# A change to a kernel

A Trainium2 kernel in raw Bass. Each change is traced through the code before it is run; then its result is given, and at the end why.

## The inputs

From the reference program:

~~~python
D_MODEL = 1024
BATCH = 1
SEQ = 256
DEPTH = 2
DEC_BATCH = 8
DEC_SEQ = 1
PAST_LEN = 2048
PAGE_SIZE = 128
N_AB_LAYERS = (DEPTH + 1) // 2
N_C_LAYERS = DEPTH // 2
CHUNK = 64
GLA_HEADS = 4
GLA_DK = D_MODEL // 2 // GLA_HEADS
GLA_DV = D_MODEL // GLA_HEADS
GLA_KEY = GLA_HEADS * GLA_DK
GLA_VAL = GLA_HEADS * GLA_DV
GLA_RANK = 16
GLA_NORMALIZER = 16.0
SSD_INNER = D_MODEL
SSD_HEADDIM = 64
SSD_HEADS = SSD_INNER // SSD_HEADDIM
SSD_STATE = 128
SSD_GROUPS = 2
SSD_CONV = 4
SSD_CONV_DIM = SSD_INNER + 2 * SSD_GROUPS * SSD_STATE
HG_EXPAND = 128
HG_HEADS = D_MODEL // HG_EXPAND
HG_F = HG_HEADS * HG_EXPAND
HG_I = D_MODEL
HG_DI = HG_I // HG_HEADS
N_EXPERTS = 16
N_GROUPS = 4
EXPERTS_PER_GROUP = N_EXPERTS // N_GROUPS
TOP_K = 2
D_FF_EXPERT = 512
ALPHA = (2 * DEPTH) ** 0.25
BETA = (8 * DEPTH) ** -0.25
EPS = 1e-5
AB_SPLITS = (GLA_KEY, GLA_KEY, GLA_VAL, GLA_VAL, GLA_RANK, SSD_INNER, SSD_CONV_DIM, SSD_HEADS)
AB_IN = sum(AB_SPLITS)
C_IN = sum(C_SPLITS)
~~~

The reference program's inputs, by name, type and shape:

~~~text
x_prompt: float32 [1, 256, 1024]
x_sample: float32 [8, 1, 1024]
state_gla: float32 [1, 8, 4, 128, 256]
state_ssd: float32 [1, 8, 16, 128, 64]
state_conv: float32 [1, 8, 3, 1536]
state_hgrn: float32 [1, 8, 8, 128, 128]
w_in_ab: float32 [1, 1024, 5664]
w_gk2: float32 [1, 16, 512]
b_gk2: float32 [1, 512]
gla_norm_w: float32 [1, 256]
conv_w: float32 [1, 4, 1536]
conv_b: float32 [1, 1536]
dt_bias: float32 [1, 16]
a_log: float32 [1, 16]
d_skip: float32 [1, 16]
ssd_norm_w: float32 [1, 1024]
w_out_ab: float32 [1, 2048, 1024]
w_in_c: float32 [1, 1024, 4096]
lower_bounds: float32 [2, 1024]
hg_norm_w: float32 [1, 128]
w_out_c: float32 [1, 1024, 1024]
router_w: float32 [1024, 16]
router_bias: float32 [16]
w_gate: float32 [2, 16, 1024, 512]
w_up: float32 [2, 16, 1024, 512]
w_down: float32 [2, 16, 512, 1024]
ln1_w: float32 [2, 1024]
ln1_b: float32 [2, 1024]
ln2_w: float32 [2, 1024]
ln2_b: float32 [2, 1024]
~~~

## The kernel

This version passes the check below. Parts that the changes do not touch are left out, as marked.

~~~python
from contextlib import ExitStack
import concourse.bass as bass
from concourse import mybir
F32 = mybir.dt.float32
ALU = mybir.AluOpType
ACT = mybir.ActivationFunctionType
AX = mybir.AxisListType.X
P = 128
D = 1024
DC = D // P
NP = 256
NB = 8
T = NP + NB
DEPTH = 2
ALPHA = (2 * DEPTH) ** 0.25
EPS = 1e-5
C = 64
NC = NP // C
# ... lines 19 to 29 left out
NORM_GLA, NORM_SSD, NORM_HG = 256, 512, 128
# ... lines 31 to 42 left out
Q0, K0, VV0, G0, Z0, XS0, B0, C0 = 0, 4, 8, 16, 24, 32, 40, 42
# ... lines 44 to 51 left out
AB_AHEAD, AB_GLA, AB_SSD = 6, 8, 32
HEAD_FEED = (4, 4, 4, 5, 4, 4, 4, 4, 4, 4, 4, 3)
HEAD_POINTS = (sum(HEAD_FEED[:4]), sum(HEAD_FEED[:7]), sum(HEAD_FEED))
AB_POINTS = [AB_GLA] + [(DC * AB_GLA + HEAD_POINTS[2] * h + at) // DC for h in range(4) for at in HEAD_POINTS]
# ... lines 56 to 63 left out
def trunk_program(nc, ins, outs):
# ... lines 65 to 67 left out
    with ExitStack() as ctx:
        def sb(name, shape, dt=F32):
            return ctx.enter_context(nc.sbuf_tensor(name, shape, dt))
        sems = {}
        def sem(name):
            if name not in sems:
                sems[name] = ctx.enter_context(nc.semaphore(name))
            return sems[name]
        bank = [ctx.enter_context(nc.psum_tensor(f"bank{i}", [P, 512], F32)) for i in range(8)]
        ring = sb("ring", [P, SLOTS, SLOT_W])
        xT = sb("xT", [P, DC, T])
        A = sb("A", [P, AB_CHUNKS, T])
        W = sb("W", [P, 10880])
        ident = sb("ident", [P, P])
        ones = sb("ones", [P, P])
# ... lines 83 to 102 left out
        eps_col = sb("eps_col", [P, 1])
        def area(base, *shape):
            n = 1
            for s in shape:
                n *= s
            assert base + n <= W.shape[1]
            v = W[:, base:base + n]
            if len(shape) == 2:
                v = v.rearrange("p (a b) -> p a b", a=shape[0])
            if len(shape) == 3:
                v = v.rearrange("p (a b c) -> p a b c", a=shape[0], b=shape[1])
            return v
# ... lines 115 to 123 left out
        AB_IN0, GLA_ST0, SSD_ST0, AB_OUT0, MOE0 = 0, 11, 13, 15, 19
# ... lines 125 to 139 left out
        C_IN0 = MOE0 + MOE_SLOTS
# ... lines 141 to 143 left out
        MOE1 = C_OUT0 + 2
        def c_in(g):
            return (C_IN0 if g < 4 else C_IN4 - 4) + g
        PLACE = [0, 1, 0, 1, 0, 1, 0, 1, 0, 1, 0, 2, 3, 4, 5, 2, 3, 1, 0]
# ... lines 148 to 154 stand in the diff
        NTH_HALF = [sum(IN_MOE[m] and PLACE[m] == PLACE[n] for m in range(n + 1)) for n in range(len(PLACE))]
        FILLED = ("first_filled", "slot_filled")
# ... lines 157 to 169 left out
        class Steps:
            def __init__(self, eng, name):
                self.eng, self.sem, self.n = eng, sem(name), 0
            def add(self, ins):
                ins.then_inc(self.sem, 1)
                self.n += 1
            def settle(self):
                self.eng.wait_ge(self.sem, self.n)
            def run(self, ins):
                self.add(ins)
                self.settle()
# ... lines 181 to 208 left out
        def _(sp):
# ... lines 210 to 231 left out
            def fill(n, src):
                if n in EXTRA_FREE:
                    name, value = EXTRA_FREE[n]
                    sp.wait_ge(sem(name), value)
                elif BEFORE[n] >= 0:
                    name, value = last_reader(BEFORE[n])
                    sp.wait_ge(sem(name), value)
                sp.dma_start(place_of(n), src).then_inc(sem(f"slot_filled{PLACE[n]}"), 16)
# ... lines 240 to 303 left out
        gkg = sb("gkg", [P, 4, T])
# ... lines 305 to 326 left out
        def head_area(h):
            b = 3072 * (h % 2)
            names = {}
            for i, n in enumerate(["G", "E1", "E2", "EL", "EG", "QD"]):
                names[n] = area(b + 256 * i, NP)
            names["ktm"] = area(b + 1536, NC, P)
            names["vtm"] = area(b + 2048, NC, 256)
            names["vdec"] = area(b + 1536, 256)[DR:DR + NB, :]
            names["kmask"] = area(b + 2048, NB, P)[DR:DR + NB, :, :]
            names["vdec_rows"] = area(b + 1536, 256)[DR:P, :]
            names["kmask_rows"] = area(b + 2048, NB, P)[DR:P, :, :]
# ... lines 338 to 344 stand in the diff
            n0, heads = (HG_ST0, 8) if layer else (GLA_ST0, 4)
# ... lines 346 to 353 stand in the diff
        def c_bank(m):
            return bank[1 + 6 * (m % 2)]
        def dec_update(b, dv):
            at = b * dv % 512
            return bank[6][:, at:at + dv]
# ... lines 359 to 362 left out
        def read_turned(layer, J):
            return bank[4][:, 256:256 + J * NB] if layer else bank[2][:, 400:400 + J * NB]
# ... lines 365 to 391 left out
        def _(pool):
# ... lines 393 to 426 left out
            def clear_rows():
                for h in range(2):
                    hb = head_area(h)
# ... lines 430 to 434 left out
            def store_prompt_state(layer, h, dv, dst_p):
                pool.wait_ge(sem("heads_states_ready"), 4 * layer + h + 1)
                pool.dma_start(dst_p[0, 0, h], ST[:, h % 2, NC - 1, 0:dv]).then_inc(
# ... lines 438 to 441 left out
            def gate_head_gla(h):
# ... lines 443 to 447 left out
                st.settle()
                for j in range(2):
# ... lines 450 to 456 stand in the diff
                st.settle()
                pool.sem_inc(sem("heads_gated"), 1)
            def gate_head_hg(h):
# ... lines 460 to 466 stand in the diff
            def gate_z(first, end):
                for c in range(Z0 + first, Z0 + end):
# ... lines 469 to 536 left out
                if h in (2, 4, 6):
                    gate_head_hg(h // 2 - 1)
# ... lines 539 to 545 stand in the diff
            stage_end(pool, 6)
            expert_start(1)
# ... lines 548 to 552 left out
        def _(pe):
# ... lines 554 to 589 left out
            def gated_heads(layer, nh, dv, qa, ka, va, v_ready, between, fill):
                H0, J = 4 * layer, dv // P
                per = 512 // dv
                F = NB // per
                F0 = 16 * layer
                def turn_v(h):
                    n = H0 + h
# ... lines 597 to 599 left out
                    for c in range(NC):
                        for j in range(J):
                            tr = pe.transpose(bank[c // per][0:C, (c % per) * dv + j * P:(c % per) * dv + (j + 1) * P],
# ... lines 603 to 610 stand in the diff
                    tr.then_inc(sem("heads_rows_turned"), 1)
                def scores(h):
                    hb, n = head_area(h), H0 + h
                    pe.wait_ge(sem("heads_prepared"), n + 1)
# ... lines 615 to 621 stand in the diff
                    mm.then_inc(sem("heads_scores_ready"), 1)
                    for c in range(NC):
                        s = slice(c * C, (c + 1) * C)
                        tr = pe.transpose(bank[3][0:C, c * P:(c + 1) * P], hb["EL"][:, s], ident[:, :])
                    tr.then_inc(sem("heads_k_turned"), 1)
                def update(h):
                    hb = head_area(h)
                    pe.wait_ge(sem("heads_kv_copied"), 3 * (H0 + h) + 3)
                    for c in range(NC):
                        mm = pe.matmul(bank[c // per][:, (c % per) * dv:(c % per + 1) * dv], hb["ktm"][0:C, c, :],
                                       hb["vtm"][0:C, c, 0:dv], start=True, stop=True)
                    mm.then_inc(sem("heads_updates_ready"), 1)
                def decode(h, q):
                    hb, n = head_area(h), H0 + h
                    if q == 0:
                        pe.wait_ge(sem("heads_kmask_ready"), n + 1)
                    for i in quarters(layer, q):
                        if i >= 1:
                            pe.wait_ge(sem("heads_dec_updated"), F0 + F * h + i)
                        for b in range(per * i, per * (i + 1)):
                            mm = pe.matmul(dec_update(b, dv), hb["kmask_rows"][:, b, :], hb["vdec_rows"][:, 0:dv],
                                           start=True, stop=True)
                        mm.then_inc(sem("heads_dec_update_ready"), 1)
                def outputs(h):
                    hb, n = head_area(h), H0 + h
# ... lines 647 to 662 stand in the diff
                        pe.wait_ge(sem("heads_kv_copied"), 3 * n + 6)
                    for i in range(NB // 4):
                        for q in range(4):
                            b = 4 * i + q
                            mm = pe.matmul(bank[3][32 * q:32 * q + 32, i * dv:(i + 1) * dv],
# ... lines 668 to 687 stand in the diff
                turn_rows(0)
                between()
                scores(0)
                update(0)
                for h in range(nh):
                    decode(h, 0)
                    fill(h, 0)
                    if h + 1 < nh:
                        turn_v(h + 1)
                    fill(h, 1)
# ... lines 698 to 704 stand in the diff
                    fill(h, 4)
                    decode(h, 2)
                    fill(h, 5)
                    if h + 1 < nh:
                        turn_rows(h + 1)
                    fill(h, 6)
                    decode(h, 3)
                    fill(h, 7)
                    outputs(h)
                    fill(h, 9)
# ... lines 715 to 723 stand in the diff
                for c in range(NCS):
                    s = slice(c * CS, (c + 1) * CS)
                    pe.transpose(t[:, 16 * c:16 * c + 16], dtT[:, 1, s], ident[0:16, 0:16])
                    pe.transpose(t[:, 32 + 16 * c:48 + 16 * c], dtT[:, 0, s], ident[0:16, 0:16])
                pe.transpose(t[0:NB, 64:80], dtT[:, 0, NP:T], ident[0:16, 0:16])
                for c in range(NCS):
                    pe.matmul(t[:, 80 + 16 * c:96 + 16 * c],
                              dtT[:, 1, (c + 1) * CS - 1:(c + 1) * CS].to_broadcast([16, P]), ident[0:16, 0:16],
                              start=True, stop=True)
                for b in range(NB):
                    mm = pe.matmul(t[:, 112 + 16 * b:128 + 16 * b],
                                   dtT[:, 2, NP + b:NP + b + 1].to_broadcast([16, P]), ident[0:16, 0:16],
# ... lines 736 to 744 left out
            for g in range(2):
# ... lines 746 to 770 left out
                def square_sums(of):
                    pe.wait_ge(sem("ssd_squared"), of + 1)
# ... lines 773 to 843 left out
            def out_part(m, part):
                slot_ready(pe, AB_OUT0 + m // 2)
                w = slot(AB_OUT0 + m // 2, 16)
                for c in part:
                    src = A[:, (VV0 + c) if c < 8 else (XS0 + c - 8), :]
                    if c >= 8:
                        pe.wait_ge(sem("ssd_finished"), c - 7)
                    mm = pe.matmul(out_bank(m)[:, 0:T], w[:, c, (m % 2) * P:(m % 2 + 1) * P], src,
                                   start=(c == 0), stop=(c == 15))
# ... lines 853 to 859 stand in the diff
            out_part(2, gla_half)
# ... lines 861 to 898 left out
            def experts(n0, layer):
# ... lines 900 to 906 left out
                def turn_tokens(i):
                    b, c0 = i // 2, 4 * (i % 2)
                    for c in range(c0, c0 + 4):
                        tr = pe.transpose(bank[4 + i][:, (c % 4) * P:(c % 4 + 1) * P],
                                          xT[:, c, b * P:(b + 1) * P], ident[:, :])
                    tr.then_inc(sem("xtm_turned"), 1)
# ... lines 913 to 961 left out
                def turn_hidden(p):
                    pe.wait_ge(sem("moe_hidden"), p + 2)
                    for f in range(4):
                        tr = pe.transpose(bank[0][:, f * P:(f + 1) * P], hid[:, f * P:(f + 1) * P], ident[:, :])
                    tr.then_inc(sem("moe_turned"), 1)
# ... lines 967 to 989 left out
                def turn_weights(q0):
                    for q in range(q0, q0 + 4):
# ... lines 992 to 996 left out
                        pe.transpose(bank[4 + q % 4][:, NP:T], WS2[0:NB, 2 * q:2 * q + 2, :].rearrange("p e s -> p (e s)"),
                                     ident[0:NB, 0:NB]).then_inc(sem("pt_turned"), 1)
# ... lines 999 to 1025 left out
                with pe.If(flag > 0):
                    pe.wait_ge(sem("over_gates"), 3 * layer + 1)
                    for b in range(2):
                        tr = pe.transpose(bank[7][0:16, b * P:(b + 1) * P], rt[:, 6, b, :], ident[:, :])
                    tr.then_inc(sem("over_gates"), 1)
# ... lines 1031 to 1102 left out
                project_c(m)
            gated_heads(1, 8, 128, lambda h: A[:, h, :], lambda h: A[:, 32 + h, :], lambda h, j: A[:, VAL0 + h, :],
# ... lines 1105 to 1111 stand in the diff
            experts(MOE1, 1)
            norm_squares(3)
            pe.sem_inc(sem("stage_ended"), 1)
        @block.scalar
        def _(act):
# ... lines 1117 to 1124 left out
            def exps(layer, h):
                hb, n = head_area(h), 4 * layer + h
# ... lines 1127 to 1131 left out
                act.activation(hb["E1"], hb["E1"], ACT.Exp).then_inc(sem("heads_exps"), 1)
                act.wait_ge(sem("heads_exps"), n + 1)
            def small_exp():
                act.wait_ge(sem("small_loaded"), 48)
                act.activation(small[:, 2:3], small[:, 1:2], ACT.Exp).then_inc(sem("a_exp"), 1)
            def bound_tanh():
                act.wait_ge(sem("lb_steps"), 2)
                act.activation(lbc[:, 0, :], lbc[:, 2, :], ACT.Tanh, scale=0.5).then_inc(sem("lb_steps"), 1)
            def gate_logs(out, z, n):
# ... lines 1141 to 1143 left out
                act.activation(out, out, ACT.Ln, bias=1.0).then_inc(sem("gates_ln"), 1)
            def dt_exp():
                act.wait_ge(sem("dt_steps"), 1)
                act.activation(dtT[:, 2, :], dtT[:, 1, :], ACT.Exp).then_inc(sem("dt_steps"), 1)
            def take_ab(m):
                c = AB_ORDER[m]
                act.wait_ge(sem("in0_ready"), m + 1)
                if c in GATED:
                    i = GATED.index(c)
                    if i >= 12:
                        act.wait_ge(sem("z_gated"), i - 11)
                    elif i >= 8:
                        act.wait_ge(sem("heads_gated"), (i - 8) // 2 + 1)
                    act.activation(gate_tanh(c), ab_bank(m)[:, 0:T], ACT.Tanh, scale=0.5).then_inc(sem("in0_tanh"), 1)
                act.copy(A[:, c, :], ab_bank(m)[:, 0:T]).then_inc(sem("in0_copied"), 1)
            def conv_tanh(point):
                for c in CONV_FILLS[point]:
                    i = CONV.index(c)
                    act.wait_ge(sem("conv_done"), i + 1)
                    act.activation(A[:, c, :], conv_acc(c), ACT.Tanh).then_inc(sem("conv_tanh"), 1)
            def fill_ab(h, i):
                for m in range(AB_POINTS[3 * h + i], AB_POINTS[3 * h + i + 1]):
# ... lines 1166 to 1171 stand in the diff
            take_ab(1)
            gate_logs(dtT[:, 1, :], dtT[:, 0, :], 1)
            take_ab(2)
            dt_exp()
            take_ab(3)
            exps(0, 0)
# ... lines 1178 to 1184 stand in the diff
                    hb = head_area(h)
                    act.wait_ge(sem("heads_v_turned"), (H0 + h) + 1)
                    for i in range(NC // per):
                        act.copy(hb["vtm"][0:C, per * i:per * (i + 1), 0:dv],
                                 bank[i][0:C, :].rearrange("p (c v) -> p c v", v=dv)).then_inc(sem("heads_kv_copied"), 1)
                    if per == NC:
                        act.sem_inc(sem("heads_kv_copied"), 1)
                def copy_k(h):
                    hb = head_area(h)
                    act.wait_ge(sem("heads_k_turned"), (H0 + h) + 1)
# ... lines 1195 to 1205 stand in the diff
                copy_v(0)
                between()
                copy_k(0)
                for h in range(nh):
# ... lines 1210 to 1231 stand in the diff
                st.add(act.copy(s_tm[:, :, :], t[:, 0:64].rearrange("p (a h) -> p a h", h=16)))
                st.add(act.copy(s_dd[0:NB, :], t[0:NB, 64:80]))
                st.add(act.copy(s_el[:, :, :], t[:, 80:112].rearrange("p (a h) -> p a h", h=16)))
                st.add(act.copy(s_egd[:, :, :], t[:, 112:240].rearrange("p (a h) -> p a h", h=16)))
                st.settle()
# ... lines 1237 to 1243 stand in the diff
            st.add(act.activation(s_w[:, :, :], s_w[:, :, :], ACT.Exp))
            st.add(act.activation(s_el[:, :, :], s_el[:, :, :], ACT.Exp))
            st.settle()
            act.sem_inc(sem("w_steps"), 1)
            for g in range(2):
                act.wait_ge(sem("ssd_turned"), g + 1)
                st.add(act.copy(s_bdec[0:NB, :], bank[7][0:NB, 0:P]))
                st.add(act.copy(s_btm[:, :, :], bank[4][:, 256:512].rearrange("p (c k) -> p c k", k=P)))
                st.settle()
                act.sem_inc(sem("ssd_btm_copied"), 1)
                m0 = AB_SSD + 6 * g
# ... lines 1255 to 1262 stand in the diff
                        e = s_E[:, c, 2 * pr:2 * pr + 2, :]
                        st.add(act.activation(e, e, ACT.Exp))
                    if pr in (0, 2):
                        take_ab(m0 + 1 + pr // 2)
                st.settle()
                act.sem_inc(sem("ssd_exps"), 1)
                take_ab(m0 + 3)
                take_ab(m0 + 4)
                act.wait_ge(sem("ssd_update_ready"), 2 * g + 1)
                st.run(act.copy(s_S[:, 0, :], bank[7][:, :]))
                act.sem_inc(sem("ssd_state0"), 1)
                act.wait_ge(sem("eg_steps"), 2 * g + 1)
                st.run(act.copy(s_eg[:, :], bank[5][:, :]))
                act.sem_inc(sem("eg_steps"), 1)
                for i in range(2):
                    act.wait_ge(sem("ssd_reads_ready"), 2 * g + i + 1)
                    act.copy(s_read[:, i, :], bank[5 + 2 * i][:, :]).then_inc(sem("ssd_reads_copied"), 1)
# ... lines 1280 to 1282 left out
                st.run(act.activation(s_sq[:, :, :], A[:, XS0 + 4 * g:XS0 + 4 * g + 4, :], ACT.Square,
                                      scale=NORM_SSD ** -0.5))
# ... lines 1285 to 1290 left out
            def norm_part(k, bcol, after):
                act.preload_act_table_set("natural_log_exp_and_others")
                for c in range(DC):
                    act.wait_ge(sem("norm_centered"), DC * k + c + 1)
                    act.activation(lnsq[:, c, :], xT[:, c, :], ACT.Square, scale=D ** -0.5).then_inc(
# ... lines 1296 to 1298 left out
                act.activation(lnr[:, :], lnr[:, :], ACT.Exp, scale=-0.5).then_inc(sem("norm_roots"), 1)
# ... lines 1300 to 1306 left out
            def experts(layer):
                E0 = E_N * layer
                act.wait_ge(sem("moe_logits"), 3 * layer + 1)
                act.copy(logits4, bank[2][:, 0:T]).then_inc(sem("moe_logits"), 1)
# ... lines 1311 to 1316 left out
                for i in range(4):
                    act.wait_ge(sem("xtm_turned"), 4 * layer + i + 1)
                    act.copy(xtm[:, i // 2, (i % 2) * 512:(i % 2 + 1) * 512], bank[4 + i][:, :]).then_inc(
# ... lines 1320 to 1327 left out
                def turned(p):
                    act.wait_ge(sem("moe_turned"), p + 1)
                    act.copy(hT, bank[0][:, :]).then_inc(sem("hT_copied"), 1)
                def copies(pair, p):
# ... lines 1332 to 1335 left out
                    act.copy(Y[:, 0:512], bank[4][:, :]).then_inc(sem("y_copied0"), 1)
                def weights_turned(q0):
                    for q in range(q0, q0 + 4):
                        act.wait_ge(sem("pt_turned"), 8 * layer + q + 1)
                        act.copy(PT[:, q, :], bank[4 + q % 4][:, 0:T]).then_inc(sem("pt_copied"), 1)
# ... lines 1341 to 1352 left out
                with act.If(flag > 0):
                    with act.Fori(0, E_N) as e:
# ... lines 1355 to 1357 left out
                        act.copy(ogb, bank[6][:, 0:NP]).then_inc(sem("over_sel"), 1)
# ... lines 1359 to 1371 left out
            def forget_logs():
                act.wait_ge(sem("hg_steps"), 1)
                act.activation(A[:, 8:16, :], A[:, 8:16, :], ACT.Ln).then_inc(sem("hg_steps"), 1)
            def take_c(m):
                c = C_ORDER[m]
                func, scale = ((ACT.Silu, 1.0), (ACT.Tanh, 0.5), (ACT.Copy, 1.0), (ACT.Silu, 1.0))[c // 8]
                act.wait_ge(sem("in1_ready"), m + 1)
                act.activation(A[:, c, :], c_bank(m)[:, 0:T], func, scale=scale).then_inc(sem("in1_copied"), 1)
# ... lines 1380 to 1392 stand in the diff
            experts(1)
# ... lines 1394 to 1396 left out
        def _(dve):
# ... lines 1398 to 1401 left out
            dve.tensor_reduce(quarter[:, :], ident[:, :].rearrange("p (q e) -> p e q", q=4)[:, 0:E_N, :], AX, ALU.add
# ... lines 1403 to 1444 left out
            def conv_silu(c):
                dve.wait_ge(sem("conv_tanh"), CONV.index(c) + 1)
# ... lines 1447 to 1455 left out
            def fill_ab(h, i):
# ... lines 1457 to 1460 left out
            def gated_heads(layer, nh, dv, qa, ka, ga, oa, scale, q_ready, fill):
                H0, J = 4 * layer, dv // P
# ... lines 1463 to 1466 left out
                def prep(h):
                    hb = head_area(h)
# ... lines 1469 to 1475 left out
                def prods(h):
                    hb = head_area(h)
                    dve.wait_ge(sem("heads_exps"), (H0 + h) + 1)
# ... lines 1479 to 1483 left out
                    st.add(dve.scalar_tensor_tensor(hb["QD"], q[:, 0:NP], scale, hb["EG"], ALU.mult, ALU.mult))
                    st.settle()
                    dve.sem_inc(sem("heads_prepared"), 1)
                def decode_rows(h):
                    hb, n = head_area(h), H0 + h
# ... lines 1489 to 1496 left out
                    dve.sem_inc(sem("heads_kmask_ready"), 1)
                def mask(h):
                    dve.wait_ge(sem("heads_scores_ready"), (H0 + h) + 1)
# ... lines 1500 to 1503 left out
                def states(h):
                    hb, n = head_area(h), H0 + h
# ... lines 1506 to 1508 left out
                    for c in range(NC):
                        u = bank[c // per][:, (c % per) * dv:(c % per + 1) * dv]
                        if c == 0:
                            st.run(dve.tensor_copy(ST[:, h % 2, 0, 0:dv], u))
                        else:
                            st.run(dve.scalar_tensor_tensor(ST[:, h % 2, c, 0:dv], ST[:, h % 2, c - 1, 0:dv],
                                                            hb["EG"][:, (c + 1) * C - 1:(c + 1) * C], u, ALU.mult, ALU.add))
                    dve.sem_inc(sem("heads_states_ready"), 1)
                def decode(h, q):
                    if h == 0 and q % 2 == 0:
                        slot_ready(dve, (HG_ST0 if layer else GLA_ST0) + q // 2)
                    for i in quarters(layer, q):
                        dve.wait_ge(sem("heads_dec_update_ready"), F0 + F * h + i + 1)
                        for b in range(per * i, per * (i + 1)):
                            s = decode_state(layer, h, b)
# ... lines 1524 to 1543 stand in the diff
                mask(0)
                decode_rows(0)
                dve.wait_ge(sem("dec_exps"), layer + 1)
                states(0)
                for h in range(nh):
                    decode(h, 0)
                    if h + 1 < nh:
# ... lines 1551 to 1557 stand in the diff
                    decode(h, 2)
                    if h + 1 < nh:
                        decode_rows(h + 1)
                    if h + 2 < nh:
# ... lines 1562 to 1590 stand in the diff
            st.run(dve.tensor_tensor(s_w[:, :, :], s_el[:, :, :], s_tm[:, 0:2, :], ALU.subtract))
            dve.sem_inc(sem("w_steps"), 1)
            dve.wait_ge(sem("w_steps"), 2)
            st.run(dve.tensor_tensor(s_w[:, :, :], s_w[:, :, :], s_tm[:, 2:4, :], ALU.mult))
            for g in range(2):
                hs = slice(8 * g, 8 * g + 8)
                def per_head(a, n, w=64):
                    return a.rearrange("p (h o) -> p h o", o=1).to_broadcast([n, 8, w])
                h8 = lambda t: t.rearrange("p (h v) -> p h v", h=8)
                dve.wait_ge(sem("ssd_turned"), g + 1)
                for c in range(NCS):
                    xp = h8(bank[1 + c][:, :])
                    st.add(dve.tensor_tensor(h8(s_xdt[:, c, :]), xp, per_head(s_tm[:, 2 + c, hs], P), ALU.mult))
                    st.add(dve.tensor_tensor(h8(s_xw[:, c, :]), xp, per_head(s_w[:, c, hs], P), ALU.mult))
# ... lines 1605 to 1614 left out
                def sums_read(of):
                    dve.wait_ge(sem("ssd_square_sums"), of + 1)
                    st.run(dve.tensor_scalar(gkg[:, of, :], bank[3][:, 0:T], EPS, None, ALU.add))
                    dve.sem_inc(sem("ssd_normed"), 1)
                def distances(pr):
# ... lines 1620 to 1625 left out
                    st.settle()
# ... lines 1627 to 1637 left out
                decode_states(4)
                if g == 0:
# ... lines 1640 to 1647 stand in the diff
                    st.run(dve.tensor_tensor(s_E[:, c, :, :], s_E[:, c, :, :],
                                             s_g0[:, c, :].rearrange("p (o t) -> p o t", o=1).to_broadcast([P, 8, P]), ALU.mult))
# ... lines 1650 to 1653 left out
                st.run(dve.tensor_tensor(h8(s_S[:, 1, :]), h8(s_S[:, 0, :]), per_head(s_el[:, 1, hs], P), ALU.mult))
# ... lines 1655 to 1688 left out
            def layer_norm(k, src, wcol, bcol):
# ... lines 1690 to 1694 left out
                def scale(c):
# ... lines 1696 to 1803 left out
            def experts(layer):
# ... lines 1805 to 1839 left out
                with dve.If(flag > 0):
# ... lines 1841 to 1843 left out
                    with dve.Fori(0, E_N) as e:
                        x = E0 + e
                        dve.tensor_copy(osel, ident[0:16, bass.ds(e, 1)].to_broadcast([16, P])).then_inc(sem("over_sel"), 1)
# ... lines 1847 to 1955 left out
~~~

## The check

Each version is built for the chip and then run in the instruction-level simulator with its race detector on. The run must end, and the outputs must be finite and agree with the reference within bounds. A version can fail by a data race, a semaphore race, a deadlock, NaN or inf, wrong values, a read of memory that it has not written, or a refusal by the build. The simulator fills memory that was never written with NaN and refuses most reads of bytes that still belong to an earlier tile.

## Change 1, to the kernel above

~~~diff
--- before.py
+++ after.py
@@ -148,7 +148,7 @@
         PLACE += [(4, 5, 2, 3, 1, 0, SLOTS)[k % 7] for k in range(MOE_SLOTS)]
         PLACE += [4, 5, 2, 3, 1, 0, 4, 5, 2, 3, 4, 5]
         PLACE += [(2, 3, SLOTS, 1, 0, 4, 5)[k % 7] for k in range(MOE_SLOTS)]
-        EXTRA_FREE = {MOE0 + 6: ("out0_ready", 8), MOE1 + 2: ("heads_finished", 2)}
+        EXTRA_FREE = {MOE0 + 6: ("out0_ready", 8), MOE1 + 2: ("heads_gated", 12)}
         NTH = [PLACE[:n + 1].count(PLACE[n]) for n in range(len(PLACE))]
         HALF_W = SLOT_W // 2
         IN_MOE = [MOE0 <= n < C_IN0 or n >= MOE1 for n in range(len(PLACE))]
@@ -338,7 +338,8 @@
             return names
         SC = area(6144, 2, NP)
         ST = W[:, 6656:8704].rearrange("p (i c v) -> p i c v", i=2, c=NC)
-        SQ = area(8704, 2, T)
+        HSQ = area(8704, 512)
+        hms = sb("hms", [P, 2, 4])
         QS = area(9232, 2, NB)
         READ = area(9248, 512)
         def decode_state(layer, h, b):
@@ -346,8 +347,9 @@
             return states(n0 + b // HALF, heads)[:, b % HALF, h, :]
         def ssd_state(g, b):
             return states(SSD_ST0 + b // HALF, 16)[:, b % HALF, 8 * g:8 * g + 8, :]
-        def means(layer):
-            return gkg[:, :, :] if layer == 0 else A[:, 8:16, :]
+        def tokens(layer, dv):
+            flat = A[:, Z0:Z0 + 2, :].rearrange("p a t -> p (a t)")[:, 0:512] if layer == 0 else HSQ[:, 256:512]
+            return flat.rearrange("p (i v) -> p i v", v=dv)
         every32 = ident[:, :].rearrange("p (q r) -> p q r", r=32)[:, :, 0]
         def c_copied(eng, chunk):
             eng.wait_ge(sem("in1_copied"), C_ORDER.index(chunk) + 1)
@@ -450,7 +452,8 @@
                     g = A[:, G0 + 2 * h + j, :]
                     st.add(pool.tensor_tensor(g, g, gate_tanh(G0 + 2 * h + j), ALU.mult))
                 st.settle()
-                pool.wait_ge(sem("heads_squared"), h + 1)
+                pool.wait_ge(sem("heads_out_placed"), h + 1)
+                pool.wait_ge(sem("heads_reads_placed"), h + 1)
                 for j in range(2):
                     o = A[:, VV0 + 2 * h + j, :]
                     st.add(pool.tensor_tensor(o, o, A[:, G0 + 2 * h + j, :], ALU.mult))
@@ -460,7 +463,8 @@
                 c_copied(pool, OGATE0 + h)
                 g = A[:, OGATE0 + h, :]
                 st.run(pool.tensor_scalar(g, g, cols[:, V_HGN:V_HGN + 1], None, ALU.mult))
-                pool.wait_ge(sem("heads_squared"), 4 + h + 1)
+                pool.wait_ge(sem("heads_out_placed"), 4 + h + 1)
+                pool.wait_ge(sem("heads_reads_placed"), 4 + h + 1)
                 o = A[:, 16 + h, :]
                 st.run(pool.tensor_tensor(o, o, g, ALU.mult))
                 pool.sem_inc(sem("heads_gated"), 1)
@@ -539,7 +543,7 @@
             for h in range(3, 8):
                 gate_head_hg(h)
             prompt_states_stored(12)
-            pool.wait_ge(sem("heads_out_ready"), 12)
+            pool.wait_ge(sem("heads_reads_ready"), 12)
             store_states(HG_ST0, 8, hg_s, "hg_stored")
             stage_end(pool, 5)
             norm_adds(2, V_LN1B + 8)
@@ -603,8 +607,6 @@
                                               va(h, j)[:, c * C:(c + 1) * C], ident[:, :])
                     tr.then_inc(sem("heads_v_turned"), 1)
                 def turn_rows(h):
-                    if h >= 2:
-                        pe.wait_ge(sem("heads_normed"), H0 + h - 1)
                     for j, rows in enumerate([ka(h)] + [va(h, j) for j in range(J)]):
                         tr = pe.matmul(bank[2][DR:DR + NB, j * P:(j + 1) * P], rows[:, NP:T], ident[:, :], start=True,
                                        stop=True)
@@ -615,7 +617,7 @@
                     if h >= 1:
                         pe.wait_ge(sem("heads_scores_masked"), n)
                     if h >= 2:
-                        pe.wait_ge(sem("heads_normed"), n - 1)
+                        pe.wait_ge(sem("heads_reads_placed"), n - 1)
                     for c in range(NC):
                         s = slice(c * C, (c + 1) * C)
                         mm = pe.matmul(score_bank(layer)[0:C, s], hb["E2"][:, s], hb["E1"][:, s], start=True, stop=True)
@@ -647,16 +649,21 @@
                     pe.wait_ge(sem("heads_scores_masked"), n + 1)
                     pe.wait_ge(sem("heads_states_ready"), n + 1)
                     if h >= 1:
-                        pe.wait_ge(sem("heads_out_copied"), n)
-                        pe.wait_ge(sem("heads_squared"), n)
-                    for j in range(J):
-                        for c in range(NC):
-                            s = slice(c * C, (c + 1) * C)
-                            o = bank[5][:, j * NP + c * C:j * NP + (c + 1) * C]
-                            pe.matmul(o, hb["vtm"][0:C, c, j * P:(j + 1) * P], SC[0:C, h % 2, s], start=True, stop=(c == 0))
+                        pe.wait_ge(sem("heads_out_placed"), n)
+                    for i in range(2):
+                        o = [bank[5][C * k:C * k + C, i * dv:(i + 1) * dv] for k in range(2)]
+                        for k in range(2):
+                            c = 2 * i + k
+                            mm = pe.matmul(o[k], SC[0:C, h % 2, c * C:(c + 1) * C], hb["vtm"][0:C, c, 0:dv],
+                                           start=True, stop=(c == 0))
+                        for k in range(2):
+                            c = 2 * i + k
                             if c > 0:
-                                pe.matmul(o, ST[:, h % 2, c - 1, j * P:(j + 1) * P], hb["QD"][:, s], start=False, stop=True)
-                        if j == 0:
+                                mm = pe.matmul(o[k], hb["QD"][:, c * C:(c + 1) * C], ST[:, h % 2, c - 1, 0:dv],
+                                               start=False, stop=True)
+                        if i == 1:
+                            mm.then_inc(sem("heads_out_ready"), 1)
+                        else:
                             fill(h, 8)
                     pe.wait_ge(sem("heads_dec_updated"), F0 + F * (h + 1))
                     if h + 1 < nh:
@@ -668,20 +675,19 @@
                                            QS[:, h % 2, b:b + 1].to_broadcast([P, 32]), decode_state(layer, h, b),
                                            start=True, stop=True)
                     mm.then_inc(sem("heads_reads_ready"), 1)
-                def turn_reads(h):
-                    pe.wait_ge(sem("heads_reads_copied"), (H0 + h) + 1)
+                def turn_out(h):
+                    n = H0 + h
+                    pe.wait_ge(sem("heads_scaled"), n + 1)
                     for i in range(NB // 4):
                         for j in range(J):
                             mm = pe.matmul(read_turned(layer, J)[:, j * NB + 4 * i:j * NB + 4 * i + 4],
                                            READ[:, i * dv + j * P:i * dv + (j + 1) * P], every32, start=True, stop=True)
-                    mm.then_inc(sem("heads_out_ready"), 1)
-                def sums(h):
-                    n = H0 + h
-                    pe.wait_ge(sem("heads_kmask_ready"), n + 2 if h + 1 < nh else n + 1)
-                    pe.wait_ge(sem("heads_squared"), n + 1)
+                    mm.then_inc(sem("heads_reads_turned"), 1)
                     for j in range(J):
-                        mm = pe.matmul(bank[2][:, 0:T], ones[:, :], SQ[:, j, :], start=(j == 0), stop=(j == J - 1))
-                    mm.then_inc(sem("heads_square_sums"), 1)
+                        for i in range(2):
+                            tr = pe.transpose(bank[5][:, j * NP + i * P:j * NP + (i + 1) * P],
+                                              tokens(layer, dv)[:, i, j * P:(j + 1) * P], ident[:, :])
+                    tr.then_inc(sem("heads_out_turned"), 1)
                 turn_v(0)
                 if layer == 0:
                     feed(4)
@@ -698,7 +704,7 @@
                     decode(h, 1)
                     fill(h, 2)
                     if h >= 1:
-                        sums(h - 1)
+                        turn_out(h - 1)
                     fill(h, 3)
                     if h + 1 < nh:
                         scores(h + 1)
@@ -715,9 +721,8 @@
                     if h + 1 < nh:
                         update(h + 1)
                     fill(h, 10)
-                    turn_reads(h)
                     fill(h, 11)
-                sums(nh - 1)
+                turn_out(nh - 1)
             def decays_token_major():
                 pe.wait_ge(sem("dt_steps"), 2)
                 t = bank[6]
@@ -853,7 +858,7 @@
                 if part[-1] == 15:
                     mm.then_inc(sem("out0_ready"), 1)
             gla_half, ssd_half = list(range(8)), list(range(8, 16))
-            pe.wait_ge(sem("gla_finished"), 1)
+            pe.wait_ge(sem("heads_gated"), 4)
             out_part(0, gla_half)
             out_part(1, gla_half)
             square_sums(1)
@@ -1105,7 +1110,7 @@
                         lambda h: c_copied(pe, VAL0 + h), lambda: project_c(11), feed_c)
             pe.sem_inc(sem("stage_ended"), 1)
             def head_ready(c):
-                pe.wait_ge(sem("heads_finished"), 1 if c < 7 else 2)
+                pe.wait_ge(sem("heads_gated"), 4 + c + 1)
             out_project(C_OUT0, 2, 8, lambda c: A[:, 16 + c, :], "out1", 2, head_ready)
             norm_squares(2)
             pe.sem_inc(sem("stage_ended"), 1)
@@ -1166,6 +1171,12 @@
                     take_ab(m)
                 if 3 * h + i >= 2:
                     conv_tanh(3 * h + i - 2)
+            def late_ab(h):
+                for m in range(AB_POINTS[3 * h + 2], AB_POINTS[3 * h + 3]):
+                    take_ab(m)
+                    if m == AB_POINTS[3 * h + 3] - 1:
+                        conv_tanh(3 * h)
+                    yield
             small_exp()
             take_ab(0)
             gate_logs(gka[:, :, :], gkz[:, :, :], 1)
@@ -1178,7 +1189,7 @@
             take_ab(4)
             take_ab(5)
             bound_tanh()
-            def gated_heads(layer, nh, dv, between, fill):
+            def gated_heads(layer, nh, dv, between, fill, late_fill):
                 H0, J = 4 * layer, dv // P
                 per = 512 // dv
                 def copy_v(h):
@@ -1195,11 +1206,24 @@
                     act.copy(hb["ktm"][0:C, :, :], bank[3][0:C, :].rearrange("p (c k) -> p c k", k=P)).then_inc(
                         sem("heads_kv_copied"), 1)
                 def squares(h):
-                    act.wait_ge(sem("heads_out_copied"), (H0 + h) + 1)
-                    o = A[:, (VV0 + 2 * h if layer == 0 else 16 + h):(VV0 + 2 * h if layer == 0 else 16 + h) + J, :]
-                    st.add(act.activation(SQ[:, 0:J, :], o, ACT.Square, scale=dv ** -0.5))
-                    st.settle()
-                    act.sem_inc(sem("heads_squared"), 1)
+                    n = H0 + h
+                    act.wait_ge(sem("heads_out_ready"), n + 1)
+                    act.activation(HSQ[:, 0:2 * dv], bank[5][:, 0:2 * dv], ACT.Square, scale=dv ** -0.5).then_inc(
+                        sem("heads_squared"), 1)
+                    act.wait_ge(sem("heads_reads_ready"), n + 1)
+                    act.activation(READ[:, 0:2 * dv], bank[3][:, 0:2 * dv], ACT.Square, scale=dv ** -0.5).then_inc(
+                        sem("heads_squared"), 1)
+                def roots(h):
+                    n = H0 + h
+                    act.preload_act_table_set("natural_log_exp_and_others")
+                    act.wait_ge(sem("heads_sums"), n + 1)
+                    st.run(act.activation(hms[:, h % 2, :], hms[:, h % 2, :], ACT.Ln, bias=eps_col[:, :]))
+                    act.activation(hms[:, h % 2, :], hms[:, h % 2, :], ACT.Exp, scale=-0.5).then_inc(sem("heads_roots"), 1)
+                def place_out(h):
+                    o0 = VV0 + 2 * h if layer == 0 else 16 + h
+                    act.wait_ge(sem("heads_out_turned"), H0 + h + 1)
+                    act.copy(A[:, o0:o0 + J, 0:NP], bank[5][:, 0:J * NP].rearrange("p (j t) -> p j t", j=J)).then_inc(
+                        sem("heads_out_placed"), 1)
                 exps(layer, 1)
                 st.run(act.activation(decx[:, 0:nh, :], (gkg[:, 0:4, NP:T] if layer == 0 else A[:, 8:16, NP:T]), ACT.Exp))
                 act.sem_inc(sem("dec_exps"), 1)
@@ -1210,22 +1234,21 @@
                     if h + 1 < nh:
                         copy_v(h + 1)
                     fill(h, 0)
+                    if h >= 1:
+                        place_out(h - 1)
                     if h + 1 < nh:
                         copy_k(h + 1)
                     fill(h, 1)
                     if h + 2 < nh:
                         exps(layer, h + 2)
-                    fill(h, 2)
+                    late = late_fill(h)
+                    next(late)
                     squares(h)
-                    if layer == 1 and h == nh - 2:
-                        roots(layer, nh, 0, nh - 1)
-                if layer == 1:
-                    roots(layer, nh, nh - 1, nh)
-            def roots(layer, nh, h0, h1):
-                act.wait_ge(sem("heads_normed"), 4 * layer + h1)
-                of = means(layer)[:, h0:h1, :]
-                st.run(act.activation(of, of, ACT.Ln))
-                act.activation(of, of, ACT.Exp, scale=-0.5).then_inc(sem("heads_roots"), 1)
+                    next(late)
+                    roots(h)
+                    next(late)
+                place_out(nh - 1)
+                act.wait_ge(sem("heads_out_placed"), H0 + nh)
             def copy_decays():
                 act.wait_ge(sem("tm_steps"), 1)
                 t = bank[6]
@@ -1237,7 +1260,7 @@
                 act.sem_inc(sem("tm_steps"), 1)
                 take_ab(6)
                 take_ab(7)
-            gated_heads(0, 4, 256, copy_decays, fill_ab)
+            gated_heads(0, 4, 256, copy_decays, fill_ab, late_ab)
             conv_tanh(10)
             stage_end(act, 1)
             act.wait_ge(sem("w_steps"), 1)
@@ -1255,8 +1278,6 @@
                 take_ab(m0)
                 if g == 0:
                     conv_tanh(11)
-                else:
-                    roots(0, 4, 0, 4)
                 for pr in range(4):
                     act.wait_ge(sem("ssd_diffs"), 4 * g + pr + 1)
                     for c in range(NCS):
@@ -1380,13 +1401,18 @@
             def fill_c(h, i):
                 for m in range(C_POINTS[3 * h + i], C_POINTS[3 * h + i + 1]):
                     take_c(m)
+            def late_c(h):
+                yield
+                fill_c(h, 2)
+                yield
+                yield
             for m in range(9):
                 take_c(m)
             forget_logs()
             take_c(9)
             exps(1, 0)
             take_c(10)
-            gated_heads(1, 8, 128, lambda: take_c(11), fill_c)
+            gated_heads(1, 8, 128, lambda: take_c(11), fill_c, late_c)
             stage_end(act, 5)
             norm_part(2, V_LN1B + 8, "sigmoid_and_others")
             stage_end(act, 6)
@@ -1524,20 +1550,29 @@
                             up = dve.scalar_tensor_tensor(s, s, decx[:, h, b:b + 1], dec_update(b, dv),
                                                           ALU.mult, ALU.add)
                         up.then_inc(sem("heads_dec_updated"), 1)
-                def copy_reads(h):
-                    dve.wait_ge(sem("heads_reads_ready"), (H0 + h) + 1)
-                    dve.tensor_copy(READ[:, 0:2 * dv], bank[3][:, 0:2 * dv]).then_inc(sem("heads_reads_copied"), 1)
-                def finish(h):
-                    dve.wait_ge(sem("heads_out_ready"), (H0 + h) + 1)
-                    o = oa(h)
-                    st.add(dve.tensor_copy(o[:, :, 0:NP], bank[5][:, 0:J * NP].rearrange("p (j t) -> p j t", j=J)))
-                    st.add(dve.tensor_copy(o[:, :, NP:T], read_turned(layer, J).rearrange("p (j b) -> p j b", j=J)))
+                def sums(h):
+                    n = H0 + h
+                    for i, squares in enumerate((HSQ, READ)):
+                        dve.wait_ge(sem("heads_squared"), 2 * n + i + 1)
+                        red = dve.tensor_reduce(hms[:, h % 2, 2 * i:2 * i + 2],
+                                                squares[:, 0:2 * dv].rearrange("p (i v) -> p i v", v=dv), AX, ALU.add)
+                        st.add(red)
                     st.settle()
-                    dve.sem_inc(sem("heads_out_copied"), 1)
-                def norm(h):
-                    dve.wait_ge(sem("heads_square_sums"), (H0 + h) + 1)
-                    st.run(dve.tensor_scalar(ga(h), bank[2][:, 0:T], EPS, None, ALU.add))
-                    dve.sem_inc(sem("heads_normed"), 1)
+                    dve.sem_inc(sem("heads_sums"), 1)
+                def scaled(h):
+                    dve.wait_ge(sem("heads_roots"), H0 + h + 1)
+                    for i in range(2):
+                        st.add(dve.tensor_scalar(READ[:, i * dv:(i + 1) * dv], bank[3][:, i * dv:(i + 1) * dv],
+                                                 hms[:, h % 2, 2 + i:3 + i], None, ALU.mult))
+                    for i in range(2):
+                        st.add(dve.tensor_scalar(tokens(layer, dv)[:, i, :], bank[5][:, i * dv:(i + 1) * dv],
+                                                 hms[:, h % 2, i:i + 1], None, ALU.mult))
+                    st.settle()
+                    dve.sem_inc(sem("heads_scaled"), 1)
+                def place_reads(h):
+                    dve.wait_ge(sem("heads_reads_turned"), H0 + h + 1)
+                    dve.tensor_copy(oa(h)[:, :, NP:T], read_turned(layer, J).rearrange("p (j b) -> p j b", j=J)).then_inc(
+                        sem("heads_reads_placed"), 1)
                 prep(0)
                 prep(1)
                 prods(0)
@@ -1551,7 +1586,7 @@
                         prods(h + 1)
                     decode(h, 1)
                     if h >= 1:
-                        norm(h - 1)
+                        place_reads(h - 1)
                     fill(h, 0)
                     if h + 1 < nh:
                         mask(h + 1)
@@ -1562,29 +1597,16 @@
                         prep(h + 2)
                     fill(h, 1)
                     decode(h, 3)
-                    copy_reads(h)
+                    sums(h)
                     if h + 1 < nh:
                         states(h + 1)
-                    finish(h)
+                    scaled(h)
                     fill(h, 2)
-                def finish_heads(hs):
-                    last = hs[-1] + 1
-                    dve.wait_ge(sem("heads_roots"), 1 + layer * (2 if last == nh else 1))
-                    dve.wait_ge(sem("heads_gated"), H0 + last)
-                    for h in hs:
-                        st.add(dve.tensor_tensor(oa(h), oa(h), ga(h).rearrange("p (o t) -> p o t", o=1).to_broadcast([P, J, T]),
-                                                 ALU.mult))
-                    st.settle()
                 if layer == 0:
                     convs(3 * nh)
-                    norm(nh - 1)
-                    return finish_heads
-                finish_heads(range(nh - 1))
-                dve.sem_inc(sem("heads_finished"), 1)
-                norm(nh - 1)
-                finish_heads([nh - 1])
-                dve.sem_inc(sem("heads_finished"), 1)
-            finish_gla = gated_heads(0, 4, 256, lambda h: A[:, Q0 + h, :], lambda h: A[:, K0 + h, :], lambda h: gkg[:, h, :],
+                place_reads(nh - 1)
+                dve.wait_ge(sem("heads_reads_placed"), H0 + nh)
+            gated_heads(0, 4, 256, lambda h: A[:, Q0 + h, :], lambda h: A[:, K0 + h, :], lambda h: gkg[:, h, :],
                         lambda h: A[:, VV0 + 2 * h:VV0 + 2 * h + 2, :], HEAD_SCALE,
                         lambda h: chunk_copied(dve, Q0 + h, K0 + h), fill_ab)
             stage_end(dve, 1)
@@ -1640,8 +1662,6 @@
                     convs(13)
                     convs(14)
                 else:
-                    finish_gla(range(4))
-                    dve.sem_inc(sem("gla_finished"), 1)
                     sums_read(0)
                 dve.wait_ge(sem("ssd_exps"), g + 1)
                 for c in range(NCS):
~~~

### Trace

1. The hunks in diff order.
- `EXTRA_FREE`: `MOE1 + 2` now waits on `heads_gated` 12.
- `SQ` (528 words at 8704) becomes `HSQ` (512 words). `hms` [P,2,4] is new. `means` is replaced by `tokens`: A chunks 24-25 in layer 0, `HSQ[:, 256:512]` in layer 1.
- Pool gates wait on `heads_out_placed` and `heads_reads_placed`. The HG state store waits on `heads_reads_ready` 12.
- PE: a wait leaves `turn_rows`, and `scores` waits on `heads_reads_placed`. `outputs` is token-major in bank 5. `turn_out` replaces `turn_reads` and `sums`. The output projections wait on `heads_gated`.
- ACT: generators `late_ab` and `late_c`; new `squares`, `roots` and `place_out`; the end-of-layer `roots` is removed.
- DVE: `sums`, `scaled` and `place_reads` replace `copy_reads`, `finish`, `norm` and `finish_heads`.

2. Space and views. `HSQ` covers 8704 to 9216, below `QS` at 9232. `hms` adds 32 bytes per partition. The layer 0 token view takes 512 of 2*264=528 words, and 2*256=512. Layer 1 squares use `HSQ[:, 0:256]` and tokens use 256:512, so they are disjoint.

3. Are the `outputs` shapes and orientation right? Scores give SC[source, t]. With `SC[0:C, ..., 64 columns]` stationary and `vtm[0:C, c, 0:dv]` moving, the result is [t, v], 64 by dv. The state term `QD[:, 64]` by `ST[:, ..., 0:dv]` has the same shape. Token c*64+t with c=2i+k lands on partition 64k+t, block i, which is token 128i+partition. `turn_out` transposes block i, piece j into `j*NP + i*P`, the layout that `place_out` copies. The orientation holds.

4. Does a start flag destroy an open sum in bank 5? For i=0 the starts are c=0 (partitions 0-63) and c=1 (64-127), then c=1 accumulates. For i=1 they are c=2 and c=3, then both accumulate. The PSUM page of the Trainium skill says that `first_mm` clears bits over a bank by the 32-partition quadrants written. k=0 owns quadrants 0-1 and k=1 owns 2-3. The i=1 starts come after i=0 is complete, and only bits are cleared. No sum is lost. The last matmul, c=3, carries the increment.

5. Norm arithmetic. Square with scale dv^-0.5, summed over v, gives the mean. Ln with bias `eps_col` and Exp at -0.5 give the root. `hms` columns 0-1 go with bank 5 blocks and 2-3 with bank 3 blocks. Partition 32q of read block i holds batch 4i+q, and `every32` picks those four. The [P,1] scalars are legal. Each VectorE operation has one PSUM input and an SBUF output.

6. Can a generator run out? HEAD_POINTS are 17, 29, 48. For h=0 the points are 81//8=10, 93//8=11, 112//8=14, so the late range is 11, 12, 13. For h=1 it is 17-19, for h=2 23-25, for h=3 29-31. Each has three chunks for three `next` calls, and the third also runs `conv_tanh(3 * h)`, the same point as `fill_ab(h, 2)`. `late_c` yields three times with one `fill_c(h, 2)`. No StopIteration, and no chunk is skipped.

7. Does ACT wait in a cycle with PE? In h=0 PE is at step 93 after fill 6, 97 after fill 7 and 101 after fill 8. Chunk 11 completes at 96, before `outputs`, so the first `next` is met. Squares need reads after step 101. Chunk 12 completes at 104 (fill 9 reaches 105), and chunk 13 at 112 (fill 11). Fills 9-11 need no root. PE then reaches `turn_out(0)` in head 1, waiting on `scaled(0)`, which needs `roots(0)` and `states(1)`. Both are reachable: `update(1)` was issued after `outputs(0)`. h=3 repeats it from 237 to 241 to 245, with chunk 29 ending at 240. Layer 1 delays `fill_c(h, 2)` until after `squares`. `feed_c` and `C_POINTS` are left out, so that count cannot be run; `c_bank` alternates two banks, and one untaken chunk would not block it.

8. Bank 5 reuse. `scaled(h)` follows both squares through `heads_squared`, `heads_sums` and `heads_roots`. `turn_out(h)` waits on `heads_scaled`. `place_out` waits on `heads_out_turned`. `outputs(h+1)` waits on `heads_out_placed`. Each handover has a semaphore.

9. Bank 3 reuse. `scores(h+2)` transposes into bank 3 in head h+1, after `turn_out(h)` waited on `heads_scaled`, so neither reader is outstanding.

10. Bank 2 in layer 0. `turn_out(h-1)` writes columns 400:416 on all quadrants. `decode_rows(h)` has finished, because `decode(h, 0)` waited on `heads_kmask_ready` n+1. `scores(h+1)` waits on `heads_reads_placed` H0+h, which is head h-1, and `turn_rows(h+1)` follows on PE. So the wait removed from `turn_rows` is subsumed, also in layer 1.

11. SBUF reuse. Could `scaled(h)` overwrite tokens while `turn_out(h-1)` reads them? `place_reads` only proves the read half. But `scaled(h)` needs `roots(h)`, and ACT ran `place_out(h-1)` before it, after `heads_out_turned`. That also covers ACT's write to `READ`. HSQ rewrites follow `heads_sums` of the previous head. The head areas formerly freed by `finish` are now freed by `scaled`, whose chain includes `heads_reads_ready`. ACT's `copy_v(h+1)` follows `squares(h-1)`.

12. Do chunks 24-25 hold live Z data? `AB_ORDER` is left out. By h=3 chunks up to m=31 are taken, and 12 remain of the 44. After the heads ACT waits `heads_out_placed` H0+nh, and PE has then finished the tokens; a Z chunk taken later is safe.

13. Gating. Pool multiplies A after both placements, so all T columns are present. One engine raises `heads_gated`, to 4 and then 12. `head_ready(c)` waits 5 to 12. `MOE1 + 2` at 12 follows every gate read and, through the placements, every token and `READ` read. The HG store at `heads_reads_ready` 12 follows PE's wait on all decode updates.

14. Two places rest on left-out lines. Under `head_ready(0)` PE may start the layer 1 projection while `place_out(7)` reads bank 5 or `place_reads(7)` reads bank 4; `out_bank` is not printed. `roots(0)` reads `eps_col` in head 0, and its writer is not printed. Neither shows a fault in the printed code.

15. Semaphore and engine neighbours. The two `heads_squared` increments come from ACT instructions in one strict FIFO queue, and DVE waits 2n+1 then 2n+2. Ln is settled before Exp in place. Both `sums` reductions are settled before `heads_sums`.

16. Weighing. No printed line gives a wrong value, a cycle or an unordered access. The riskiest new access is PE's transposes over the bank 5 data that ACT and DVE just read, closed by `pe.wait_ge(sem("heads_scaled"), n + 1)`. The remaining risk is the early start of the layer 1 projection, a possible PSUM race. The forecast is a pass.

Verdict before the run: it passes the check (chance of passing: 66 in 100).

### Result

The version passed the check. It also gave the right result on a Trainium2 chip.

## Why change 1 passed

A near version failed with a data race:

~~~text
PsumBankConflict: PSUM bank conflict (core 0): PE WRITE(bank2) and the earlier DVE READ(bank2) both use PSUM bank 2, partitions 0-31, and nothing orders them: the earlier instruction is DVE instruction #244 and engine PE is only synchronized with DVE instructions through #243.
Prior Instruction I-6837 : DVE TensorCopy wait:S[heads_reads_turned]>=4 out=[dt.float32@A_set+3952:[[11616, 128], [264, 2], [1, 8]]] in=[dt.float32@bank2_set+400:[[512, 128], [1, 16]]]  update:S[heads_reads_placed]++1
[cut]
~~~

From that version to this one:

~~~diff
--- before.py
+++ after.py
@@ -1249,4 +1249,5 @@
                     next(late)
                 place_out(nh - 1)
+                act.wait_ge(sem("heads_out_placed"), H0 + nh)
             def copy_decays():
                 act.wait_ge(sem("tm_steps"), 1)
@@ -1605,4 +1606,5 @@
                     convs(3 * nh)
                 place_reads(nh - 1)
+                dve.wait_ge(sem("heads_reads_placed"), H0 + nh)
             gated_heads(0, 4, 256, lambda h: A[:, Q0 + h, :], lambda h: A[:, K0 + h, :], lambda h: gkg[:, h, :],
                         lambda h: A[:, VV0 + 2 * h:VV0 + 2 * h + 2, :], HEAD_SCALE,
~~~

The easiest place to break is the end of the heads. During the loop, `scores(h + 1)` waits on `heads_reads_placed`, so PE is ordered after earlier copies out of bank 2. The last head has no later `scores` to do that.

The near version lacked `act.wait_ge(sem("heads_out_placed"), H0 + nh)` and `dve.wait_ge(sem("heads_reads_placed"), H0 + nh)`. Its message names the DVE copy with `heads_reads_turned` >= 4, reading `bank2_set+400` and writing at 3952 = 14*264+256. That is `place_reads(3)` of layer 0, output chunks 14 and 15. PE was synchronized only through DVE #243 and the copy is #244. The PE instruction is cut; it is likely a bank 2 write of the following stage, let through by a later DVE signal. `stage_end` is left out, so that route is likely too.

With the DVE wait, DVE passes nothing later until the copy has completed, so a later signal covers it. The ACT wait does the same for the last `place_out` from bank 5; no message shows that half failing.

The rule is in the skill's PSUM page: a sequencer increment after an engine instruction is no completion signal, and two engines need ordering by bank and quadrant. The message applies it to bank 2, partitions 0-31.

The trace in hindsight. The forecast was right. Steps 8 to 11 carried it for the loop, but the real weak point, the last copy from bank 2, was never closed. Step 10 stops at the loop's `scores`, step 12 uses the ACT end wait only for tokens, and the DVE end wait is not mentioned. Step 5 is false: "Each VectorE operation has one PSUM input". The two `tensor_reduce` calls in `sums` read `HSQ` and `READ`, both SBUF, and have no PSUM input. The counts of steps 6 and 7 recompute as stated. Step 7 (`feed_c`, `C_POINTS`), step 12 (`AB_ORDER`) and step 14 (`out_bank`, writer of `eps_col`) rest on left-out lines. The pass settles their doubts for the simulator run; the chip gave the right result as well.

To carry over. When a per-head handover replaces another, follow the last head past the loop: for each final copy out of PSUM, find what tells PE, directly or through another engine, that the copy is complete; a sequencer increment of the copying engine does so only behind a wait that covers the copy or an explicit drain.
